# A change to a kernel

A Trainium2 kernel in raw Bass. Each change is traced through the code before it is run; then its result is given, and at the end why.

## The inputs

From the reference program:

~~~python
D_MODEL = 2048
BATCH = 1
SEQ = 256
DEPTH = 1
GRID_W = 64
CTX_LEN = 256
EPS = 1e-6
A_WIDTH = D_MODEL // 2
A_HEAD = 64
A_HEADS = A_WIDTH // A_HEAD
A_DECAY_RANK = 64
A_ICLR_RANK = 64
A_LN_EPS = 64e-5
B_WIDTH = D_MODEL // 2
B_HEADS = 4
B_KEY = B_WIDTH // 2
B_DK = B_KEY // B_HEADS
B_DV = B_WIDTH // B_HEADS
B_GATE_RANK = 16
B_GATE_NORM = 16.0
B_CHUNK = 64
IN_SIZES = (3 * A_WIDTH, A_WIDTH, 2 * A_DECAY_RANK, 2 * A_ICLR_RANK,
            B_KEY, B_KEY, B_WIDTH, B_WIDTH, 2 * B_GATE_RANK, D_MODEL, D_MODEL)
P_IN = 3 * A_WIDTH + A_WIDTH + 2 * A_DECAY_RANK + 2 * A_ICLR_RANK + 2 * B_KEY + 2 * B_WIDTH + 2 * B_GATE_RANK + 2 * D_MODEL
_first_inputs = first_inputs
_narrow_inputs = first_inputs
DEPTH_2 = 2
HEAD_DIM = 128
ROPE_THETA = 10000.0
NORM_EPS = 1e-6
A_HEADS_2 = 8
A_WIDTH_2 = A_HEADS_2 * HEAD_DIM
DIL_CONFIGS = ((128, 1), (512, 4), (2048, 16))
B_VDIM = 2 * HEAD_DIM
B_WIDTH_2 = B_HEADS * B_VDIM
Q_BLOCK = 128
C_HEADS = D_MODEL // HEAD_DIM
def setup_inputs(seed=0):
    out = dict(first_inputs(seed))
    for name, value in second_inputs(seed + 1).items():
        if name != "x":
            out[name + "_2"] = value
    return out
def setup_inputs(seed=0):
    import zlib
    import numpy as np
    out = dict(_drawn_inputs(seed))
    spreads = {}
    factors = {'norm_ab_2': 4.393, 'subln_ab_2': 8.0, 'norm_c_2': 8.0, 'final_norm_2': 2.84}
    for name, (base, spread) in spreads.items():
        noise = np.random.default_rng([zlib.crc32(name.encode()), seed]).standard_normal(out[name].shape)
        drawn = base * np.exp(spread * noise) if base else spread * noise
        out[name] = __import__('jax').numpy.asarray(drawn.astype(out[name].dtype))
    for name, factor in factors.items():
        out[name] = (out[name] * factor).astype(out[name].dtype)
    return out
~~~

## The kernel

This version passes the check below. Parts that the changes do not touch are left out, as marked.

~~~python
import itertools
import math
from contextlib import ExitStack
import concourse.bass as bass
from concourse import mybir
F32 = mybir.dt.float32
F32R = mybir.dt.float32r
ALU = mybir.AluOpType
ACT = mybir.ActivationFunctionType
AX = mybir.AxisListType
P = 128
T = 256
KT = 16
UK = 8
# ... lines 15 to 20 left out
PAIRS = 8
# ... lines 22 to 25 left out
U_MOD = 64
# ... lines 27 to 61 left out
def build(nc, stream, narrow, xT, par, pair_par, gk_w, consts, consts2, outT):
    ctx = ExitStack()
    with ctx:
# ... lines 65 to 83 left out
        class Count:
            def __init__(self, handle, base, per, trips):
                self.sem, self.base, self.end = handle, base, base + per * trips
            def wait(self, eng, value):
                eng.wait_ge(self.sem, value + self.base)
        def counts(phase, spec, trips):
            out = {}
            for word in spec.split():
                name, _, per = word.partition(":")
                if free:
                    handle, base = free.pop(0)
                else:
                    handle, base = sem(f"{phase}_{name}"), 1
                    fresh.append(handle)
                if "=" in name:
                    name, per = name.split("=")
                    out[name] = Count(handle, base, int(per), 1)
                else:
                    out[name] = Count(handle, base, int(per or 1), trips)
# ... lines 103 to 110 left out
        hi_done = sem("hi_done")
        lo_done = sem("lo_done")
        unit_used = sem("unit_used")
# ... lines 114 to 118 left out
        def wait_used(eng, s):
# ... lines 120 to 123 left out
            elif not isinstance(s, int) or s >= RING:
                eng.wait_ge(unit_used, s - (RING - 1))
        def split_hi(act, slot, s):
            if isinstance(s, int):
                rounds = s // RING + 1
            else:
                i, per, k = s
                rounds = i * (per // RING) + k // RING + 1
                s = i * per + k
# ... lines 133 to 136 left out
        def split_lo(pool, slot, s):
            if not isinstance(s, int):
                i, per, k = s
                s = i * per + k
            pool.wait_ge(hi_done, s + 1)
            wait_used(pool, s)
            nc.gpsimd.tensor_tensor(wlo[slot], raw[slot], whi[slot].bitcast(F32), ALU.subtract).then_inc(lo_done, 1)
        def mm_unit(pe, slot, s, out, sel, k0, first, last):
            pe.wait_ge(lo_done, s + 1)
            ins = None
            for k in range(UK):
                mh, ml = ahi[:, sel, k0 + k, :], alo[:, sel, k0 + k, :]
                nc.tensor.matmul(out, whi[slot][:, k, :], mh, start=first and k == 0, stop=False)
# ... lines 150 to 152 left out
        def mm_tile(pe, base, i, per, k, out, sel):
            mm_unit(pe, (base + k) % RING, i * per + (base + k), out, sel, 0, True, False)
            return mm_unit(pe, (base + k + 1) % RING, i * per + (base + k + 1), out, sel, UK, False, True)
# ... lines 156 to 159 left out
        def mm_wide(pe, slot, s, bank, hl, k0, first, last, tile_ready=None):
            pe.wait_ge(lo_done, s + 1)
            both_parts = ps[:, bank, :].rearrange("p (b t) -> p b t", b=2)
            ins = None
            for k in range(UK):
                if tile_ready is not None:
                    tile_ready(k0 + k)
                nc.tensor.matmul(both_parts, whi[slot][:, k, :], hl[:, :, k0 + k, :], start=first and k == 0, stop=False)
                ins = nc.tensor.matmul(ps[:, bank, 0:T], wlo[slot][:, k, :], hl[:, 0, k0 + k, :], start=False,
                                       stop=last and k == UK - 1)
            return ins.then_inc(unit_used, 1)
        def mm_wide_tile(pe, base, i, per, k, bank, hl):
            mm_wide(pe, (base + k) % RING, i * per + (base + k), bank, hl, 0, True, False)
            return mm_wide(pe, (base + k + 1) % RING, i * per + (base + k + 1), bank, hl, UK, False, True)
# ... lines 174 to 230 left out
        GROUPS, GU, GT = 8, U_MOD // 8, KT // 8
        LORA_LOAD = {3: (0, 1), 20: (2,), 26: (3,), 36: (S_PAIR,), 50: (S_PAIR + 1,)}
        NARROW_LOAD = {3: 0, 26: 1}
        LORA_AT = {GU * (k // GT + 1) + 4 + 2 * (k % GT): k for k in range(KT - GT - 1)}
        PIECE_AT = (46, 49, 52, 54, 57, 60)
# ... lines 236 to 239 left out
        def sp_lora_units(sp, m):
            for s in LORA_LOAD.get(m, ()):
                if s >= RING:
                    sp.wait_ge(lo_done, s - RING + 1)
# ... lines 244 to 256 left out
        def sp_mod(sp):
# ... lines 258 to 260 left out
            for n in range(2, 5):
                s = S_PAIR + n
                sp.wait_ge(lo_done, s - RING + 1)
# ... lines 264 to 266 left out
        def sp_loop(sp, base, n):
            with sp.Fori(0, n // RING) as i:
                for r in range(RING):
                    sp.wait_ge(lo_done, i * RING + (base + r - RING + 1))
# ... lines 271 to 286 left out
            nc.vector.tensor_scalar(small[:, 0:32], small[:, 32:64], 0.5, None, ALU.mult).then_inc(s_cond, 1)
        def pe_norm(pe, k):
            pe.wait_ge(s_sqd if k % 2 else s_sqa, k // 2 + 1)
            j = k % 4
            nc.tensor.matmul(ps[32 * j:32 * j + 32, 7, :], meanw[:, 0:32], sq[:, j], start=k < 4, stop=k >= KT - 4)\
                .then_inc(s_sqmm, 1)
        def pe_combine(pe):
            pe.wait_ge(s_part, 1)
            nc.tensor.matmul(ps[:, 5, :], meanw, part, start=True, stop=True).then_inc(s_comb, 1)
        def pe_turn(pe, q):
            pe.wait_ge(s_row, q + 1)
            if q:
                pe.wait_ge(s_gm, q)
            out = ps[:, 6, 0:4 * KT].rearrange("p (h g b c) -> p h g b c", h=2, g=GROUPS, b=2)
            nc.tensor.matmul(out[:, :, q, :, :], row[:, q % 2, :], pick, start=True, stop=True).then_inc(s_turn, 1)
        def pe_mod(pe):
            pe.wait_ge(s_cns, 16)
            for k in range(KT):
                pe_norm(pe, k)
            pe_combine(pe)
            pe.wait_ge(s_cond, 2)
            first = proj(pe, 0)
            for m in range(U_MOD):
                q, u = m // GU, m % GU
                if q >= 2 and u == 0:
                    pe.wait_ge(s_row, q - 1)
                pe.wait_ge(mraw_in[m % DEEP], (m // DEEP + 1) * 16)
                for b in range(2):
                    for j in range(4):
                        o = 512 * b + P * j
                        ins = nc.tensor.matmul(ps[32 * j:32 * j + 32, 1 - q % 2, 0:P], wide[:, 2 * u + b, :],
                                               mraw[m % DEEP][:, o:o + P],
                                               start=u == 0 and b == 0, stop=u == GU - 1 and b == 1)
                ins.then_inc(mod_used, 1)
                if q and u == 1:
                    pe_turn(pe, q - 1)
                if m in LORA_AT:
# ... lines 324 to 333 stand in the diff
            return first
        def act_row(act, q):
            act.wait_ge(mod_used, GU * (q + 1))
            if q >= 2:
                act.wait_ge(s_turn, q - 1)
            nc.scalar.activation(row[:, q % 2, :], ps[:, 1 - q % 2, 0:P], ACT.Copy).then_inc(s_row, 1)
        def act_hh(act, k):
            for s in range(2):
                act.wait_ge(s_xn, 2 * k + s + 1)
                nc.scalar.activation(ahi[:, s, k, :], xin[:, s, k, :], ACT.Identity, bias=mod_v[:, k, s:s + 1])\
                    .then_inc(s_hhi, 1)
        def dve_group_mod(dve, q):
            dve.wait_ge(s_turn, q + 1)
            bias = pv[:, PV["b_mod"]].unsqueeze(2).broadcast_to([P, 48, 2])
            rows = ps[:, 6, 0:4 * KT].rearrange("p (n c) -> p n c", c=2)
            g = pv[:, PV["norm_g"]].unsqueeze(2).broadcast_to([P, KT, 2])
            for half in range(2):
                n = slice(KT * half + GT * q, KT * half + GT * q + GT)
                nc.vector.tensor_tensor(mod_v[:, n, :], rows[:, n, :], bias[:, n, :], ALU.add).then_inc(s_mod, 1)
            dve.wait_ge(s_mod, 2 * q + 2)
            n, kk = slice(KT + GT * q, KT + GT * q + GT), slice(GT * q, GT * q + GT)
            nc.vector.scalar_tensor_tensor(gm_v[:, kk, :], mod_v[:, n, :], 1.0, g[:, kk, :], ALU.add, ALU.mult)\
                .then_inc(s_gm, 1)
            dve.wait_ge(s_gm, q + 1)
        def dve_xn(dve, k):
            for s in range(2):
                nc.vector.scalar_tensor_tensor(xin[:, s, k, :], xin[:, s, k, :], gm_v[:, k, s:s + 1],
                                               rstd[:, T * s:T * s + T], ALU.mult, ALU.mult).then_inc(s_xn, 1)
        def dve_hl(dve, k):
            for s in range(2):
                dve.wait_ge(s_xn, 2 * k + s + 1)
                dve.wait_ge(s_hhi, 2 * k + s + 1)
                nc.vector.scalar_tensor_tensor(alo[:, s, k, :], xin[:, s, k, :], mod_v[:, k, s:s + 1],
                                               ahi[:, s, k, :].bitcast(F32), ALU.add, ALU.subtract).then_inc(s_hlo, 1)
        def act_narrow(act, n):
            act.wait_ge(nraw_in[n], 16)
            nc.scalar.activation(nhi[:, n, 0:NW], nraw[n], ACT.Copy).then_inc(nhi_done, 1)
        def act_mod(act):
# ... lines 372 to 387 left out
            for q in range(GROUPS):
                act_row(act, q)
                for k in range(GT * q, GT * q + GT):
# ... lines 391 to 400 left out
        def dve_mod(dve):
# ... lines 402 to 407 left out
            for q in range(GROUPS):
# ... lines 409 to 411 left out
                for k in range(GT * q, GT * q + GT + 1):
                    if k < GT * q + GT:
                        dve_xn(dve, k)
                    if k > GT * q:
                        dve_hl(dve, k - 1)
                if q == 4:
                    dve.wait_ge(lo_done, S_PAIR)
# ... lines 419 to 423 left out
        def pe_lora(pe, kt):
# ... lines 425 to 436 left out
            pe.wait_ge(lo_done, 2 * half + 2)
# ... lines 438 to 470 left out
        turns = [area(1024).rearrange(dd, d=2) for _ in range(2)]
        halves = [area(512) for _ in range(2)]
# ... lines 473 to 492 left out
        decays = [area(16).rearrange("p (q d) -> p q d", d=2) for _ in range(2)]
# ... lines 494 to 501 left out
        params = [area(NPP) for _ in range(2)]
# ... lines 503 to 510 left out
        eye = cns[:, CN["eye"]]
        keep = cns[:, CN["keep"]]
        ORDER = ((4, 5, 6, 7, 0, 1, 2, 3), (7, 6, 5, 4, 3, 2, 1, 0))
        LEVELS = 5
        names = ("pst_in:16 hp:3 pad_k:2 pad_v:2 pad_r:1 conv_k:12 conv_v:12 conv_r:9 kk:1 kksq:1 "
                 "nrm_mm:1 lnn:1 rsn:1 kkn_ok:1 lora_mm:4 tw_ok:2 ta_ok:2 logw:1 cw:2 exps:2 ar_ok:4 dec_ok:3 "
                 "be1:1 be_ok:1 kd:1 kd2:1 ka_ok:1 rho_ok:1 bon1:1 bon_ok:1 zc:1 tz:1 z_ok:1 bonus_mm:1 bonp_ok:1 "
                 "prod_b:1 prod_a:1 prod_k:2 prod_q:2 ev_mb:2 ev_x1:2 ev_x:2 ev_mk:2 ev_q:2 "
                 "t_mm:10 xt_ev:10 y_mm:9 y_ev:9 x_mm:8 x_up:8 xtf_mm:1 xtf:2 "
                 "bt_mm:2 kt_mm:2 vt_mm:1 bt_ok:2 kt_ok:2 vt_ok:1 rhs_mm:8 rhs_ev:8 u_mm:8 u_ev:8 s_mm:7 st_ok:13 "
                 "kept:12 rho_mm:4 taken:7 out_mm:1 ys1:1 ys_ok:1 mean_mm:1 dev_ok:1 dsq:1 var_mm:1 lnv:1 rsv:1 y1:1 y2:1 pair_done:1 "
                 "kconst=3 pad_zero=3 headr=1 ksh:1 ksl:1 mh=7 ml=7 vh=7 ysq=7 bh:1 bl:1")
        R = counts("r", names, PAIRS)
        def pair_unit(j, n):
            return S_PAIR + j * U_PAIR + n
        def sp_pairs(sp):
            for i in range(PAIRS):
                if i < 2:
                    sp.dma_start(params[i], pair_par[i]).then_inc(R["pst_in"].sem, 16)
                for n in range(0 if i else 5, U_PAIR):
                    s = pair_unit(i, n)
                    sp.wait_ge(lo_done, s - RING + 1)
                    load_unit(sp, s % RING, U_BASE + s)
        def side(n):
            return slice(C * n, C * n + C)
        def quarter(n, d):
            return slice(C * n + H * d, C * n + H * d + H)
        def cell(h, a, b=0):
            o = (h * 4 + a * 2 + b) * C
            return slice(o, o + C)
        def chunk(c):
            return slice(C * c, C * c + C)
        H = C // 2
        def cell_x(d, h, a, e):
            o = (((h * 2 + a) * 2 + d) * 2 + e) * C
            return slice(o, o + C)
        def spaced(x, n):
# ... lines 548 to 560 stand in the diff
                if (k + 1) % per == 0:
                    yield
        def key_bank(j):
            return 1 if j else 5
# ... lines 565 to 571 stand in the diff
                pe.wait_ge(s_root, 1)
            yield from tile(0, ps[:, key_bank(j), :], both, 1)
            if j:
                R["bonp_ok"].wait(pe, j)
            yield from tile(2, ps[:, 0, 0:T], 0, 2)
            if j:
                R["pad_k"].wait(pe, 2 * j + 2)
            yield from tile(4, ps[:, 1, :], both, 1)
            R["lnn"].wait(pe, j + 1)
            yield from tile(6, ps[:, 0, 0:T], 0, 2)
        def gla_first(pe):
            R["pad_v"].wait(pe, 2 * PAIRS)
            for u in range(2):
                yield from pieces(pe, S_GLA + u, ps[:, 1, :], both, UK * u, 1)
            R["bonp_ok"].wait(pe, PAIRS)
            for n in range(2):
                for u in range(2):
                    yield from pieces(pe, S_GLA + 2 + 2 * n + u, ps[:, 0, T * n:T * n + T], 0, UK * u, 2)
            for u in range(2):
                yield from pieces(pe, S_GLA + 6 + u, ps[:, 2, :], both, UK * u, 1)
        def pe_lora_out(pe, j, a):
            for d in range(2):
                nc.tensor.matmul(ps[:, 6 + d, :], params[j % 2][side(d), PP_W2 + P * a:PP_W2 + P * a + P],
                                 LWA[side(d), a, :], start=True, stop=True).then_inc(R["lora_mm"].sem, 1)
        def head_sum(out, high, low):
            nc.tensor.matmul(out, headr, high, start=True, stop=False)
            return nc.tensor.matmul(out, headr, low, start=False, stop=True)
        def pe_knorm(pe, j):
            if not j:
                R["headr"].wait(pe, 1)
            R["ksl"].wait(pe, j + 1)
            R["pad_r"].wait(pe, j + 1)
            head_sum(ps[:, 0, :], key_hi, key_lo).then_inc(R["nrm_mm"].sem, 1)
        def both_ways(q):
            for d in range(2):
                c = ORDER[d][q]
                for h in range(2):
                    yield d, h, c // 2, c % 2, c // 4, c // 2 % 2, chunk(c)
        def cells():
            return itertools.product(range(2), range(2), range(2), range(2))
        FILL = ((2, 1, 1),) * 7 + ((2, 2, 0),)
        FILL_LAST = ((1, 1, 0),) * 8
# ... lines 614 to 621 stand in the diff
                    for c in range(8):
                        for h in range(2):
                            ins = nc.tensor.matmul(ps[side(c % 2), bank + h, cell(d, c // 4, c // 2 % 2)],
                                                   left[side(h), d, chunk(c)], right[side(h), d, chunk(c)],
                                                   start=True, stop=True)
                return ins
            def keys(h):
                for d in range(2):
                    for c in range(8):
                        ins = nc.tensor.matmul(ps[side(c % 2), 7, cell(d, c // 4, c // 2 % 2)],
                                               KA[side(h), d, chunk(c)], AL[side(h), d, chunk(c)], start=True, stop=True)
                ins.then_inc(R["prod_k"].sem, 1)
            def queries(h):
                for kind, vec in enumerate((BE, KA)):
                    for d in range(2):
                        for c in range(4):
                            o = ((d * 2 + kind) * 2 + c // 2) * C
                            ins = nc.tensor.matmul(ps[side(c % 2), 7, o:o + C], vec[side(h), d, chunk(c)],
                                                   RHO[side(h), d, chunk(c)], start=True, stop=True)
                ins.then_inc(R["prod_q"].sem, 1)
            def merged(lv, d):
                for h, a, e, b in cells():
                    o = (h * 2 + a) * H
                    ins = nc.tensor.matmul(ps[side(e), 2 + 2 * d + b, o:o + H], MB[side(b), d, cell(h, a, e)],
                                           halved(X[side(b), cell_x(d, h, a, e)], lv, d), start=True, stop=True)
                ins.then_inc(R["y_mm"].sem, 1)
            def merged_last():
                for h, a, e, b, d in itertools.product(range(2), repeat=5):
                    o, m, x = (h * 2 + a) * H, cell(h, a, e).start + H * (1 - d), cell_x(d, h, a, e).start + H * d
                    p = quarter(b, d)
                    ins = nc.tensor.matmul(ps[quarter(e, 1 - d), 2 + b, o:o + H], MB[p, d, m:m + H], X[p, x:x + H],
                                           start=True, stop=True)
                ins.then_inc(R["y_mm"].sem, 1)
            def grown(lv, d):
                for h, a, b, e in cells():
                    y = ((b * 2 + h) * 2 + a) * H
                    ins = nc.tensor.matmul(spaced(ps[side(b), 2 + 2 * d + e, :], lv)[:, :, h * 2 + a, :],
                                           XT[side(e), d, cell(h, a, b)],
                                           YY[side(e), d, y:y + H].rearrange("p (q m) -> p q m", m=1 << lv),
                                           start=True, stop=True)
                ins.then_inc(R["x_mm"].sem, 1)
            def grown_last():
                for h, a, b, e, d in itertools.product(range(2), repeat=5):
                    o, y = ((h * 2 + a) * 2 + b) * H, (h * 2 + a) * H
                    x = cell(h, a, b).start + H * (1 - d)
                    p = quarter(e, 1 - d)
                    ins = nc.tensor.matmul(ps[quarter(e, d), 4, o:o + H], YY5[p, b, y:y + H], XT[p, d, x:x + H],
                                           start=True, stop=True)
# ... lines 670 to 678 stand in the diff
            def turn(lv, d):
                if d:
                    R["xt_ev"].wait(pe, i * 10 + 1)
                elif i:
                    R["ys_ok"].wait(pe, i)
                for t in range(4):
                    ins = nc.tensor.transpose(ps[:, 6, P * t:P * t + P], X[:, P * (t * 2 + d):P * (t * 2 + d) + P], ident)
                ins.then_inc(R["t_mm"].sem, 1)
            def turned(vec):
                for t in range(4):
                    ins = nc.tensor.transpose(ps[:, 7, P * t:P * t + P], vec[:, P * t:P * t + P], ident)
                return ins
            def to_tokens(lv):
                if lv == 1:
                    turned(BE[:, 0, :]).then_inc(R["bt_mm"].sem, 1)
                elif lv == 2:
                    R["ev_mk"].wait(pe, i * 2 + 1)
                    turned(BE[:, 1, :]).then_inc(R["bt_mm"].sem, 1)
                elif lv == 3:
                    R["ev_mk"].wait(pe, i * 2 + 2)
                    turned(KA[:, 0, :]).then_inc(R["kt_mm"].sem, 1)
                elif lv == 4:
                    R["ev_q"].wait(pe, i * 2 + 1)
                    turned(KA[:, 1, :]).then_inc(R["kt_mm"].sem, 1)
                else:
                    R["ev_q"].wait(pe, i * 2 + 2)
                    R["conv_v"].wait(pe, i * 12 + 12)
                    turned(vc).then_inc(R["vt_mm"].sem, 1)
            def products(lv):
                if lv == 1:
                    R["bt_ok"].wait(pe, i * 2 + 1)
                    keys(0)
                elif lv == 2:
                    R["bt_ok"].wait(pe, i * 2 + 2)
                    keys(1)
                elif lv == 3:
                    R["kt_ok"].wait(pe, i * 2 + 1)
                    R["rho_ok"].wait(pe, i + 1)
                    queries(0)
                elif lv == 4:
                    R["kt_ok"].wait(pe, i * 2 + 2)
                    queries(1)
            R["be_ok"].wait(pe, i + 1)
            R["ar_ok"].wait(pe, i * 4 + 4)
            square(BE, AL, 2).then_inc(R["prod_b"].sem, 1)
            fill(1)
            square(AL, BE, 4).then_inc(R["prod_a"].sem, 1)
            fill(2)
            pe.addr_align(256, offset=100, max_nops=0)
            R["ka_ok"].wait(pe, i + 1)
            R["zc"].wait(pe, i + 1)
# ... lines 730 to 737 stand in the diff
                        R["ev_x"].wait(pe, i * 2 + d + 1)
                    else:
                        R["x_up"].wait(pe, i * 8 + (lv - 2) * 2 + d + 1)
                    merged(lv, d)
                if lv == 1:
                    turn(lv, 0)
                else:
                    turn_tiles(lv)
                fill(1)
                to_tokens(lv)
                if lv == 1:
                    turn(lv, 1)
# ... lines 750 to 759 stand in the diff
            R["x_up"].wait(pe, i * 8 + 8)
# ... lines 761 to 777 stand in the diff
                    ins = nc.tensor.matmul(ps[side(e), 2 + h, 0:C], MK[side(b), d, cell(h, a, e)], VT[side(b), tile, side(h)],
                                           start=True, stop=q == 0, skip_group_check=True)
                return ins
            fills = FILL if j < PAIRS else FILL_LAST
            R["vt_ok"].wait(pe, i + 1)
            taken_in(0).then_inc(R["rhs_mm"].sem, 1)
            if j < PAIRS:
                R["hp"].wait(pe, j * 3 + 3)
                pe_lora_out(pe, j, 0)
# ... lines 787 to 804 stand in the diff
                ins.then_inc(R["u_mm"].sem, 1)
                if q >= 4:
                    for d, h, tile, b, a, e, cols in both_ways(q):
                        ins = nc.tensor.matmul(ps[side(h), 6 + d, cols], old[side(h), d], RHO[side(h), d, cols],
                                               start=q == 4, stop=False, skip_group_check=True)
                    ins.then_inc(R["rho_mm"].sem, 1)
                if q < 7:
# ... lines 812 to 818 stand in the diff
                R["u_ev"].wait(pe, i * 8 + q + 1)
                if q < 7:
                    for d, h, tile, b, a, e, cols in both_ways(q):
                        ins = nc.tensor.matmul(ps[side(h), 4 + d, 0:C], BT[side(b), d, tile, side(h)], UU[side(b), side(h)],
                                               start=False, stop=True, skip_group_check=True)
# ... lines 824 to 830 stand in the diff
                        ins = nc.tensor.matmul(ps[side(h), 6 + d, cols], UU[side(b), side(h)], BKR5[side(b), h, 0, d, tile],
                                               start=False, stop=q == 7, skip_group_check=True)
                    if q == 7:
# ... lines 834 to 852 stand in the diff
                pass
            for i in range(PAIRS):
                feed = proj(pe, i + 1) if i + 1 < PAIRS else gla_first(pe)
                pe_inverse(pe, i, feed)
                pe_scan(pe, i, feed)
            return feed
        def image(bank):
            return ps[:, bank, 0:T].rearrange("p (y x) -> p y x", y=4)
        def act_hi(act, j, n):
            s = pair_unit(j, n)
            split_hi(act, s % RING, s)
        def act_tanh_w(act, j):
            if j:
                R["xtf"].wait(act, j * 2)
            for d in range(2):
                R["lora_mm"].wait(act, j * 4 + d + 1)
                nc.scalar.activation(turns[j % 2][:, d, :], ps[:, 6 + d, :], ACT.Tanh, bias=hpar[:, d:d + 1],
                                     scale=0.5).then_inc(R["tw_ok"].sem, 1)
        def act_tanh_a(act, j):
            for d in range(2):
                R["lora_mm"].wait(act, j * 4 + 2 + d + 1)
                nc.scalar.activation(TA[:, d, :], ps[:, 6 + d, :], ACT.Tanh, bias=hpar[:, 2 + d:3 + d],
                                     scale=0.5).then_inc(R["ta_ok"].sem, 1)
        def act_pad_k(act, j):
            act.wait_ge(unit_used, pair_unit(j, 2))
            if j:
                R["conv_v"].wait(act, j * 12)
            nc.scalar.activation(padk[:, 1:5, 1:65], image(key_bank(j)), ACT.Copy).then_inc(R["pad_k"].sem, 1)
            nc.scalar.activation(padc[:, 1:257], ps[:, key_bank(j), T:], ACT.Copy).then_inc(R["pad_k"].sem, 1)
        def act_pad_r(act, j):
            act.wait_ge(unit_used, pair_unit(j, 4))
            if j:
                R["conv_r"].wait(act, j * 9)
            nc.scalar.activation(padr[:, 1:5, 1:65], image(0), ACT.Copy).then_inc(R["pad_r"].sem, 1)
        def act_pad_v(act, j):
            act.wait_ge(unit_used, pair_unit(j, 6))
# ... lines 889 to 918 left out
        def act_var_ln(act, i, bank=0):
            R["var_mm"].wait(act, i + 1)
            nc.scalar.activation(yrs, ps[:, bank, T:], ACT.Ln, bias=kst_[:, 1:2]).then_inc(R["lnv"].sem, 1)
        def act_var_exp(act, i):
            R["lnv"].wait(act, i + 1)
            nc.scalar.activation(yrs, yrs, ACT.Exp, scale=-0.5).then_inc(R["rsv"].sem, 1)
        def act_inverse(act, i):
# ... lines 926 to 941 left out
            act.wait_ge(unit_used, pair_unit(i, 8))
# ... lines 943 to 1066 left out
        def pool_pairs(pool):
# ... lines 1068 to 1071 left out
            pool.wait_ge(lo_done, pair_unit(1, 1))
            with pool.Fori(0, PAIRS - 1) as i:
                for k in range(U_PAIR):
                    split_lo(pool, pair_unit(1, 1 + k) % RING, (i, U_PAIR, pair_unit(1, 1 + k)))
            for n in range(1, LEAD):
                split_lo(pool, pair_unit(PAIRS, n) % RING, pair_unit(PAIRS, n))
        def dve_lo(dve, j, n):
            s = pair_unit(j, n)
# ... lines 1080 to 1082 left out
            nc.vector.tensor_tensor(low, raw[s % RING], high.bitcast(F32), ALU.subtract).then_inc(lo_done, 1)
# ... lines 1084 to 1087 left out
        def conv(dve, j, pad, ctx_pad, out, done, ready, weights):
            R[ready[0]].wait(dve, ready[1])
            n = 9 if ctx_pad is None else 12
            ox = out[:, 0:T].rearrange("p (y x) -> p y x", y=4)
            for k in range(9):
# ... lines 1093 to 1096 left out
                else:
                    R[done].wait(dve, j * n + (k if ctx_pad is None else k + max(0, min(k - 1, 3))))
                    nc.vector.scalar_tensor_tensor(ox, win, w, ox, ALU.mult, ALU.add).then_inc(R[done].sem, 1)
                yield
                if ctx_pad is not None and 1 <= k <= 3:
# ... lines 1102 to 1109 left out
                    yield
        def dve_half(dve, j):
            pp = params[j % 2]
            R["pst_in"].wait(dve, j * 16 + 16)
            if j:
                R["ta_ok"].wait(dve, j * 2)
# ... lines 1116 to 1128 left out
        def dve_conv_k(dve, j):
            yield from conv(dve, j, padk, padc, kc, "conv_k", ("pad_k", j * 2 + 2), params[j % 2][:, PP["k"]:PP["k"] + 9])
        def dve_conv_r(dve, j):
            yield from conv(dve, j, padr, None, rc, "conv_r", ("pad_r", j + 1), params[j % 2][:, PP["r"]:PP["r"] + 9])
        def dve_conv_v(dve, j):
            if j:
                R["vt_mm"].wait(dve, j)
            yield from conv(dve, j, padk, padc, vc, "conv_v", ("pad_v", j * 2 + 2), params[j % 2][:, PP["v"]:PP["v"] + 9])
# ... lines 1137 to 1147 left out
        def dve_beta(dve, j):
            R["kkn_ok"].wait(dve, j + 1)
            R["ta_ok"].wait(dve, j * 2 + 2)
# ... lines 1151 to 1219 left out
        def go(gen, n):
            for _ in range(n):
                next(gen, None)
        def dve_inverse(dve, i, conv_v):
# ... lines 1224 to 1241 left out
            masked(MB, 2, 0, strict, "ev_mb")
            masked(MB, 3, 1, strict, "ev_mb")
# ... lines 1244 to 1264 left out
            for lv in range(1, LEVELS):
                for d in range(2):
                    R["y_mm"].wait(dve, i * 9 + (lv - 1) * 2 + d + 1)
                    nc.vector.tensor_tensor(YY[:, d, 0:T].rearrange("p (b c t) -> p b c t", b=2, c=4),
                                            ps[:, 2 + 2 * d:4 + 2 * d, 0:P].rearrange("p b (c t) -> p b c t", c=4),
                                            merge[:, lv - 1, d].unsqueeze(1).unsqueeze(1).broadcast_to([P, 2, 4, H]),
                                            ALU.mult).then_inc(R["y_ev"].sem, 1)
# ... lines 1272 to 1277 left out
                if lv == 3:
                    R["bh"].wait(dve, i + 1)
                    nc.vector.tensor_tensor(sum_lo, bon, sum_hi.bitcast(F32), ALU.subtract).then_inc(R["bl"].sem, 1)
# ... lines 1281 to 1294 left out
            nc.vector.tensor_copy(YY5, ps[:, 2:4, 0:P]).then_inc(R["y_ev"].sem, 1)
# ... lines 1296 to 1298 left out
            for d, rows in enumerate((last[:, 1, C - 1:C], last[:, 0, 0:1])):
                xt = halved(XT[:, d, :], LEVELS, 1 - d)
                nc.vector.scalar_tensor_tensor(xt, ps[:, 4, 0:T].rearrange("p (c t) -> p c t", t=H), rows, xt,
                                               ALU.mult, ALU.add).then_inc(R["xtf"].sem, 1)
# ... lines 1303 to 1398 left out
        zg = area(512)
        sqg = area(512)
        rsg = area(256)
        DEC = area(16).rearrange("p (d c) -> p d c", d=2)
        SUF = area(16).rearrange("p (d c) -> p d c", d=2)
        gkw_all, gkw, gbias = kck, pad0[:, 0:256], pad0[:, 256:260]
        gmask = cns[:, CN["gmask"]].rearrange("p (d t) -> p d t", d=2)
        names = ("gw_in=16 gw_ok:2 gk_mm:2 vf_ok:2 gabs:2 gexp:1 gln:1 gl1:2 gl2:1 gc:2 dif:2 eq:1 ekn:1 eks:1 dec:2 "
                 "qd_ok:1 ki_ok:1 ks_ok:1 att_mm:1 at_ok:2 vt_mm:1 vt_ok:1 kst_mm:1 kst_ok:1 ds_mm:4 "
                 "suf:4 st_ok:8 o_step:3 o_mm:1 tz:2 z_ok:2 sq:1 ms_mm:1 lns:1 rs:1 y1:2 head_done:1 const=6")
        free.extend(((mod_used, U_MOD), (s_sqa, KT // 2), (s_sqd, KT // 2), (s_sqmm, KT), (s_xn, 2 * KT),
                     (s_hhi, 2 * KT), (s_hlo, 2 * KT), (s_turn, GROUPS), (s_row, GROUPS), (s_mod, 2 * GROUPS), (s_gm, GROUPS), (s_par, 16), (s_cns, 16),
                     (nhi_done, 2), (nlo_done, 2), (narrow_used, 1), (s_silu, 1), (s_cond, 3), (s_ms, 2), (s_part, 1), (s_comb, 1), (s_root, 1),
                     (s_rstd, 1), (s_lcp, 3), (s_pads, 1), (s_masks, 16)))
        free.extend((handle, U_MOD // DEEP * 16) for handle in mraw_in)
        free.extend((handle, 16) for handle in s_x + nraw_in)
        retire(R)
        G = counts("g", names, GH)
        y16 = W[:, 0:KT * T].rearrange("p (k t) -> p k t", k=KT)
        Y_PARTS = (slice(0, 4), slice(4, 8), slice(8, 12), slice(12, 14), slice(14, 16))
        def q_held(i):
            return ps[:, 4, T:] if i else ps[:, 0, 0:T]
        def z_held(i, n):
            return ps[:, 0, T:] if i == 0 and n == 0 else ps[:, 4, T * n:T * n + T]
        def y_high(act, n):
            k = Y_PARTS[n]
            nc.scalar.activation(ahi[:, 1, k, :], y16[:, k, :], ACT.Copy).then_inc(M["yhi"].sem, 1)
        def y_low(dve, n):
            k = Y_PARTS[n]
            M["yhi"].wait(dve, n + 1)
            nc.vector.tensor_tensor(alo[:, 1, k, :], y16[:, k, :], ahi[:, 1, k, :].bitcast(F32), ALU.subtract)\
                .then_inc(M["ylo"].sem, 1)
        def pe_gates(pe, i):
            G["gw_ok"].wait(pe, 2 * i + 2)
            for d in range(2):
                nc.tensor.matmul(ps[:, 5 + d, :], gkw[0:32, P * d:P * d + P], LG[:, :], start=True, stop=True)\
# ... lines 1435 to 1441 stand in the diff
            pe_gates(pe, 0)
            R["ys_ok"].wait(pe, PAIRS)
            nc.tensor.matmul(ps[:, 3, 0:T], headw, ysum, start=True, stop=True).then_inc(R["mean_mm"].sem, 1)
            fill(4)
            R["dsq"].wait(pe, PAIRS)
            nc.tensor.matmul(ps[:, 3, T:], headw, ytmp, start=True, stop=True).then_inc(R["var_mm"].sem, 1)
            for _ in feed:
                pass
            R["lnv"].wait(pe, PAIRS)
        def pe_gla(pe, feed):
            for i in range(GH):
                def tile(k, out, sel):
                    mm_tile(pe, S_GLA, i, U_GLA, k, out, sel)
                def next_v(u):
                    s = S_GLA + (i + 1) * U_GLA + u
                    mm_unit(pe, s % RING, s, ps[:, 1, :], both, UK * u, u == 0, u == 1)
                if i == 0:
                    pe_gla_first(pe, feed)
                else:
                    G["z_ok"].wait(pe, 2 * i)
                    tile(2, q_held(i), 0)
                    tile(4, ps[:, 4, 0:T], 0)
                    G["st_ok"].wait(pe, 8 * i)
                    pe_gates(pe, i)
                    tile(6, ps[:, 2, :], both)
                tile(8, ps[:, 3, :], both)
                G["qd_ok"].wait(pe, i + 1)
                G["ki_ok"].wait(pe, i + 1)
                if i:
                    G["lns"].wait(pe, i)
                for d in range(2):
                    for c in range(2):
                        t = slice(P * c, P * c + P)
                        ins = nc.tensor.matmul(ps[:, 7, (2 * d + c) * P:(2 * d + c) * P + P], KI[:, d, t], QD[:, d, t],
                                               start=True, stop=True)
                ins.then_inc(G["att_mm"].sem, 1)
# ... lines 1478 to 1799 left out
        def sp_merge(sp):
            with sp.Fori(0, KT // 2) as i:
                for r in range(2 * U_MERGE):
                    sp.wait_ge(lo_done, i * (2 * U_MERGE) + (S_MERGE + r - RING + 1))
# ... lines 1804 to 1860 left out
        S = {}
        def out_phase(name, base, gate, hl, ready, gain, width, split, act_then):
# ... lines 1863 to 1866 left out
            def pe_(pe):
                if base == S_OUT1:
                    M["mix"].wait(pe, KT - 1)
                def body(i, first=False):
                    for u in range(2):
                        for n in range(2):
                            if u == 0 and not first:
                                done.wait(pe, i * 2 + n - 1)
                            k = base + 2 * u + n
                            mm_wide(pe, k % RING, i * RING + k, bank + n, hl, UK * u, u == 0, u == 1,
                                    tile_ready=(lambda t: ready(pe, t)) if first else None)
# ... lines 1878 to 1882 left out
            def act_(act):
# ... lines 1884 to 1907 left out
                for i in range(KT // 2):
                    for k, n in ((3, 0), (4, 1), (5, None), (6, None)):
                        if base != S_OUT3 or i * RING + k < last:
                            hi(i, k)
                        if n is not None:
# ... lines 1913 to 2079 left out
        def head_phase(name, base, heads, maskname, y0, out, ready, scale, pe_between, residual):
# ... lines 2081 to 2083 left out
            def pe_(pe):
                def unit(i, k, k0):
                    mm_wide(pe, (base + k) % RING, i * U_HEAD + (base + k), 0, acts[:, :, 0], k0, k0 == 0, k0 > 0)
# ... lines 2087 to 2159 left out
            def dve_(dve):
                def body(i, first=False):
                    if not first:
# ... lines 2163 to 2173 left out
                    if first and residual:
# ... lines 2175 to 2231 left out
        def diff_phase(name, base, heads, y0, scale):
# ... lines 2233 to 2239 left out
            def pe_(pe):
                def unit(i, k, k0):
                    mm_wide(pe, (base + k) % RING, i * U_DIFF + (base + k), 0, acts[:, :, 0], k0, k0 == 0, k0 > 0)
                def body(i, more):
                    def tile(k):
                        mm_wide_tile(pe, base, i, U_DIFF, k, k // 2 % 4, acts[:, :, 0])
                    def wide(k, k0):
                        mm_wide(pe, (base + k) % RING, i * U_DIFF + (base + k), 3, acts[:, :, 0], k0, k0 == 0, k0 > 0)
# ... lines 2248 to 2436 left out
        pe_out3, act_out3, pool_out3, dve_out3, _ = out_phase("out3", S_OUT3, False, acts[:, :, 1],
# ... lines 2438 to 2450 left out
        def _(sp):
# ... lines 2452 to 2460 left out
        def _(pool):
# ... lines 2462 to 2472 left out
        def _(act):
# ... lines 2474 to 2488 left out
        def _(dve):
# ... lines 2490 to 2509 left out
        def _(pe):
# ... lines 2511 to 2561 left out
def kernel(x, c, ctx, c_ctx, w_mod, b_mod, norm_g, w_in, conv_w, a_w0, a_w2, a_a0, a_a2, a_k_k, a_k_a,
# ... lines 2563 to 2566 left out
    from concourse.bass_utils import run_bass_kernel_spmd
# ... lines 2568 to 2629 left out
~~~

## The check

Each version is built for the chip and then run in the instruction-level simulator with its race detector on. The run must end, and the outputs must be finite and agree with the reference within bounds. A version can fail by a data race, a semaphore race, a deadlock, NaN or inf, wrong values, a read of memory that it has not written, or a refusal by the build. The simulator fills memory that was never written with NaN and refuses most reads of bytes that still belong to an earlier tile.

## Change 1, to the kernel above

~~~diff
--- before.py
+++ after.py
@@ -324,10 +324,12 @@
                     pe_lora(pe, LORA_AT[m])
                 if m in PIECE_AT:
                     next(first)
-            next(first)
+                    next(first)
+            for _ in range(2):
+                next(first)
             pe_turn(pe, GROUPS - 1)
             pe_lora(pe, KT - GT - 1)
-            for _ in range(len(PIECE_AT) + 1, KT - GT):
+            for _ in range(2 * len(PIECE_AT) + 2, 2 * (KT - GT)):
                 next(first)
             for k in range(KT - GT, KT):
                 pe_lora(pe, k)
@@ -548,13 +550,18 @@
             return x.rearrange("p (q g m) -> p q g m", g=16, m=1 << n)
         def halved(x, n, d):
             return x.rearrange("p (q two m) -> p q two m", two=2, m=1 << n)[:, :, d, :]
-        def pieces(pe, s, out, sel, k0, per):
+        def pieces(pe, s, out, sel, k0, per, waited=False, then=None):
             high, low = parts_of(s)
-            pe.wait_ge(lo_done, s + 1)
+            if not waited:
+                pe.wait_ge(lo_done, s + 1)
             for k in range(UK):
                 mh, ml = ahi[:, sel, k0 + k, :], alo[:, sel, k0 + k, :]
                 nc.tensor.matmul(out, high[:, k, :], mh, start=k0 + k == 0, stop=False)
+                if k == UK - 1 and then is not None:
+                    pe.wait_ge(lo_done, then + 1)
                 nc.tensor.matmul(out, high[:, k, :], ml, start=False, stop=False)
+                if (k + 1) % per == 0:
+                    yield
                 ins = nc.tensor.matmul(out, low[:, k, :], mh, start=False, stop=k0 + k == KT - 1)
                 if k == UK - 1:
                     ins.then_inc(unit_used, 1)
@@ -565,7 +572,8 @@
         def proj(pe, j):
             def tile(n, out, sel, per):
                 for u in range(2):
-                    yield from pieces(pe, pair_unit(j, n + u), out, sel, UK * u, per)
+                    yield from pieces(pe, pair_unit(j, n + u), out, sel, UK * u, per, waited=n > 0 and u == 0,
+                                      then=pair_unit(j, n + 2) if u and n < 6 else None)
             if j:
                 R["pad_v"].wait(pe, 2 * j)
             else:
@@ -614,8 +622,11 @@
         def pe_inverse(pe, i, feed):
             AL, RHO = turns[i % 2], halves[i % 2].rearrange(dd, d=2)
             X = turns[1 - i % 2].rearrange("p d t -> p (d t)")
-            def fill(n):
-                for _ in range(n):
+            def fill(n, due=None):
+                for m in range(n):
+                    next(feed, None)
+                    if due is not None and m == n - 1:
+                        due()
                     next(feed, None)
             def square(left, right, bank):
                 for d in range(2):
@@ -670,9 +681,9 @@
                 ins.then_inc(R["xtf_mm"].sem, 1)
             def turn_tiles(lv):
                 R["xt_ev"].wait(pe, i * 10 + 2 * lv - 2)
-                if lv == 2 and i:
-                    R["lnv"].wait(pe, i)
                 for d, t, b in itertools.product(range(2), range(4), range(2)):
+                    if lv == 2 and i and (d, t, b) == (0, 0, 1):
+                        R["lnv"].wait(pe, i)
                     o, x = C * (4 * d + t), P * (t * 2 + d)
                     ins = nc.tensor.transpose(ps[:, (6, 0)[b], o:o + C], X[side(b), x:x + P], ident[side(b), side(b)])
                 ins.then_inc(R["t_mm"].sem, 2)
@@ -730,8 +741,7 @@
             if i:
                 R["ml"].wait(pe, i)
                 head_sum(ps[:, 0, 0:T], sum_hi, sum_lo).then_inc(R["mean_mm"].sem, 1)
-            fill(2)
-            R["ev_mb"].wait(pe, i * 2 + 2)
+            fill(2, lambda: R["ev_mb"].wait(pe, i * 2 + 2))
             for lv in range(1, LEVELS):
                 for d in range(2):
                     if lv == 1:
@@ -750,10 +760,11 @@
                     if i:
                         R["dsq"].wait(pe, i)
                         head_sum(ps[:, 0, T:], sum_hi, sum_lo).then_inc(R["var_mm"].sem, 1)
-                fill(1)
+                fill(1, lambda: R["y_ev"].wait(pe, i * 9 + (lv - 1) * 2 + 1))
                 R["xt_ev"].wait(pe, i * 10 + lv * 2)
                 for d in range(2):
-                    R["y_ev"].wait(pe, i * 9 + (lv - 1) * 2 + d + 1)
+                    if d:
+                        R["y_ev"].wait(pe, i * 9 + (lv - 1) * 2 + 2)
                     grown(lv, d)
                 products(lv)
             fill(1)
@@ -761,17 +772,19 @@
             merged_last()
             turn_tiles(LEVELS)
             to_tokens(LEVELS)
-            fill(2)
+            fill(2, lambda: R["bl"].wait(pe, i + 1))
             R["xt_ev"].wait(pe, i * 10 + 10)
-            R["bl"].wait(pe, i + 1)
             head_sum(ps[:, 0, 0:T], sum_hi, sum_lo).then_inc(R["bonus_mm"].sem, 1)
             R["y_ev"].wait(pe, i * 9 + 9)
             grown_last()
         def pe_scan(pe, i, feed):
             j = i + 1
             AL, RHO = turns[i % 2], halves[i % 2].rearrange(dd, d=2)
-            def fill(n):
-                for _ in range(n):
+            def fill(n, due=None):
+                for m in range(n):
+                    next(feed, None)
+                    if due is not None and m == n - 1:
+                        due()
                     next(feed, None)
             def taken_in(q):
                 for d, h, tile, b, a, e, cols in both_ways(q):
@@ -787,18 +800,20 @@
             for q in range(8):
                 old = ST[:, q % 2]
                 if q:
-                    R["taken"].wait(pe, i * 7 + q)
+                    if not fills[q - 1][2]:
+                        R["taken"].wait(pe, i * 7 + q)
                     R["st_ok"].wait(pe, i * 13 + 2 * q - 1)
                     for d, h, tile, b, a, e, cols in both_ways(q):
                         ins = nc.tensor.matmul(ps[side(e), 2 + h, 0:C], AL[side(h), d, cols], old[side(h), d],
                                                start=False, stop=True, skip_group_check=True)
                     ins.then_inc(R["rhs_mm"].sem, 1)
-                fill(fills[q][0])
-                if q == 4 and j < PAIRS:
-                    R["ta_ok"].wait(pe, j * 2 + 2)
+                if q == 0:
+                    fill(fills[q][0], lambda: R["xtf"].wait(pe, i * 2 + 2))
+                elif q == 4 and j < PAIRS:
+                    fill(fills[q][0], lambda: R["ta_ok"].wait(pe, j * 2 + 2))
+                else:
+                    fill(fills[q][0])
                 R["rhs_ev"].wait(pe, i * 8 + q + 1)
-                if q == 0:
-                    R["xtf"].wait(pe, i * 2 + 2)
                 for d, h, tile, b, a, e, cols in both_ways(q):
                     ins = nc.tensor.matmul(ps[side(b), 2 + h, C:2 * C], XT[side(e), d, cell(h, a, b)], RR[side(e), side(h)],
                                            start=True, stop=True)
@@ -812,7 +827,7 @@
                     for d, h, tile, b, a, e, cols in both_ways(q):
                         nc.tensor.matmul(ps[side(h), 4 + d, 0:C], KTK[side(b), d, tile, side(h)], VT[side(b), tile, side(h)],
                                          start=True, stop=False, skip_group_check=True)
-                fill(fills[q][1])
+                fill(fills[q][1], (lambda: R["rho_mm"].wait(pe, i * 4 + 4)) if q == 7 else None)
                 if q == 1 and j < PAIRS:
                     R["tw_ok"].wait(pe, j * 2 + 2)
                     pe_lora_out(pe, j, 1)
@@ -824,7 +839,8 @@
                     ins.then_inc(R["s_mm"].sem, 1)
                     taken_in(q + 1).then_inc(R["taken"].sem, 1)
                 if q >= 4:
-                    R["rho_mm"].wait(pe, i * 4 + q - 3)
+                    if q < 7:
+                        R["rho_mm"].wait(pe, i * 4 + q - 3)
                     for d, h, tile, b, a, e, cols in both_ways(q):
                         nc.tensor.matmul(ps[side(h), 6 + d, cols], VT[side(b), tile, side(h)], BKR5[side(b), h, 1, d, tile],
                                          start=False, stop=False, skip_group_check=True)
@@ -834,19 +850,19 @@
                         ins.then_inc(R["out_mm"].sem, 1)
                 if q == 2 and j < PAIRS:
                     pe_knorm(pe, j)
-                fill(fills[q][2])
+                fill(fills[q][2], (lambda: R["taken"].wait(pe, i * 7 + q + 1)) if q < 7 else None)
         def pe_pairs(pe, first):
-            for _ in range(2):
+            for _ in range(4):
                 next(first)
             R["hp"].wait(pe, 3)
             pe.wait_ge(s_lcp, 1)
             pe_lora_out(pe, 0, 0)
-            for _ in range(4):
+            for _ in range(8):
                 next(first)
             pe.wait_ge(s_lcp, 2)
             R["tw_ok"].wait(pe, 2)
             pe_lora_out(pe, 0, 1)
-            for _ in range(14):
+            for _ in range(28):
                 next(first)
             pe_knorm(pe, 0)
             for _ in first:
@@ -1435,7 +1451,7 @@
                     .then_inc(G["gk_mm"].sem, 1)
         def pe_gla_first(pe, feed):
             def fill(n):
-                for _ in range(n):
+                for _ in range(2 * n):
                     next(feed)
             fill(4)
             R["ys1"].wait(pe, PAIRS)
~~~

### Trace

1. The diff, in order.
- `pe_mod`: each `next(first)` is doubled, and the tail range becomes `range(2*6+2, 28)`.
- `pieces`: a second `yield` goes before the low matmul. `waited` drops the opening `lo_done` wait, and `then` waits for a later unit on the last k.
- `proj`: sets those flags.
- `fill` in `pe_inverse` and `pe_scan`: two nexts per count, with an optional `due` wait before the last one.
- `turn_tiles`: the `lnv` wait moves after the first transpose (banks 6 and 0).
- Waits on `ev_mb`, `y_ev`, `bl`, `xtf`, `ta_ok`, `rho_mm` and `taken` move into fills.
- `pe_pairs` counts become 4, 8 and 28. The `pe_gla_first` fill is doubled.

2. Yield counts. With per=1 a unit of UK=8 gave 8 yields and now gives 16; with per=2 it gave 4 and now gives 8. `proj` is 16+8+16+8 = 48 old steps, now 96. In `pe_mod` the old sum is 6+1+7 = 14. The new one is 12+2+len(range(14,28)) = 12+2+14 = 28. `pe_pairs` takes 4+8+28 = 40, which is 2*20, then drains. Each old boundary is therefore an even yield, after the low matmul.

3. Feed in the pair loop. `pe_inverse` fills 1+2+2+4*2+1+2 = 16 old steps, and FILL gives 7*4+4 = 32, so 48 in all. FILL_LAST gives 16, so `gla_first` is at 32 of 16+16+16 = 48 when `pe_gla_first` takes over. That code calls `next(feed)` with no default. Both the yields and the calls double, so a StopIteration would need the old count to overrun too.

4. Does any matmul change place? Nothing but `due()` runs between the two nexts of a fill, and every `due` is only a wait. In `pe_mod` the pairs are adjacent. The PE matmul and transpose stream is thus identical: banks, start flags and accumulation groups keep their order. The faults left are a lost order (a wait moved later or dropped) and a deadlock (a wait moved earlier).

5. Dropped opening waits. `waited` is true for n=2,4,6 with u=0. The covering wait is `then=pair_unit(j, n+2) if u and n < 6` in tiles n=0,2,4: units 2, 4 and 6. For n=2,u=0 the unit is `pair_unit(j,2)`, and the wait `then + 1` was for exactly `pair_unit(j,2)+1` on the same PE queue. Units 1, 3, 5, 7 and 0 keep their own waits. `gla_first` uses the defaults. Every read of `high` and `low` is still behind its count.

6. `lnv`, the one wait moved later. The product order gives (0,0,0), then (0,0,1). The first writes `(6, 0)[0]` = bank 6 and the second bank 0. `act_var_ln` reads `ps[:, bank, T:]` with bank=0 by default, so the transpose ahead of the wait touches another bank. Bank 6 itself is guarded by `R["xt_ev"].wait(pe, i * 10 + 2 * lv - 2)`, which stays first. The first bank 0 write is behind `lnv`.

7. `taken`. Take i=0. In iteration q=0, `taken_in(1)` increments to 1, then `fill(1, taken.wait(0*7+1))`. At q=1 the dropped wait was `i*7+1`: same value, now earlier and after its increment. At q=6 it is 7, and q=7 has fills[6][2]=1, so that one is dropped too. With FILL_LAST the third entry is 0: `fill(0, due)` never calls `due`, but `if not fills[q - 1][2]` keeps the old wait. At i=7, q=7 this waits 56, the last total of 7*8. The lambda is called within its own iteration, so q is current.

8. `rho_mm`. At q=7 the wait for i*4+4 follows the increment `ins.then_inc(R["rho_mm"].sem, 1)` of that iteration. fills[7][1] is 2 or 1, so `due` runs. For q=4..6 the old wait remains. The increment precedes the wait on one queue, so no circle.

9. The other due waits, by old piece number. Inverse: 1; 2,3; 4,5; 6,7; 8,9; 10,11; 12,13; 14; 15,16. `ev_mb` sits in piece 5 and `y_ev` in 7, 9, 11 and 13. Units end at pieces 8 and 16, so none of those holds back a `unit_used` increment. The squares feeding `ev_mb` and the `merged` feeding `y_ev` are issued earlier. `ta_ok` (piece 34) and `xtf` (piece 18) also cross no unit end. `xtf_mm` comes from `grown_last`, before the scan; the `ta_ok` producer's `pe_lora_out(pe, j, 1)` was at q=1. For j=PAIRS the q=4 branch is a plain fill, as the old condition had it.

10. `bl` does cross one: it is waited in piece 16, before the low matmul that raises `unit_used` for unit 1. Could DVE need that increment first? DVE writes `bl` in `if lv == 3`, before its lv=4 `y_ev`. PE has already waited for the lv=4 `y_ev` before `grown(4, d)`. DVE issues in order, so `bl` was past its own `bh` wait by then. No circle.

11. The early `lo_done` waits are the heavier question. In piece 16 PE now waits for unit 2 of pair j before raising `unit_used` for unit 1, and before `bonus_mm`, `xtf_mm` and `taken_in(0)`. `act_pad_k` waits `unit_used >= pair_unit(j, 2)`, that is, for unit 1. If ACT split unit 2's high only after `act_pad_k`, or after work hanging on `bonus_mm`, both would stop. The same form recurs for unit 4 in piece 24 (`act_pad_r`) and unit 6 in piece 40 (`act_pad_v`). Pair 0 has it ahead of `pe_lora_out(pe, 0, 0)`.

12. What closes it? The ring does not block: `split_hi` for s needs unit s-RING, an older one. The load needs `lo_done` for s-RING+1, also older. Pool's loop holds only `split_lo` calls, starting at `pair_unit(1, 1)`, one unit ahead of pair 1's own first. After the loop it runs `range(1, LEAD)` units beyond, which points to ACT splitting several units ahead of PE. The places of `act_hi` and `dve_lo` in their queues are left out, so this stays possible but is not shown.

13. Instruction count before `addr_align(..., max_nops=0)` at i=0: each `then` wait replaces one opening wait, and the later moved waits keep their number. No new operand, buffer or dtype appears.

14. Weighing. Data order is kept everywhere, and values cannot change with an identical matmul stream. The only open danger is a deadlock in step 11, which needs ACT to trail by a whole unit; the ring and the visible lead speak against it. The riskiest new access is the first matmul of unit 2 without its own wait, closed by `pe.wait_ge(lo_done, then + 1)`. The forecast is a pass, with deadlock as the alternative.

Verdict before the run: it passes the check (chance of passing: 80 in 100).

### Result

The version passed the check.

## Why change 1 passed

A near version failed with a data race:

~~~text
RaceCondition: Single-core race (core 0)
WRITE(whi0) without proper synchronization with prior op READ(whi0) which is PE instruction #704, but this WRITE is only synchronized with PE instructions through #699.
Prior Instruction I-8175 :  PE Matmult out=[dt.float32@ps_set+2560:[[4096, 128], [1, 512]]] in=[dt.float32r@acts_set+9984:[[16384, 128], [4096, 2], [1, 256]], dt.float32r@whi0_set+896:[[1024, 128], [1, 128]]] start_tensor_calc=False stop_tensor_calc=False tile_size=(128, 128) tile_position=(0, 0) 
[cut]
~~~

From that version to this one:

~~~diff
--- before.py
+++ after.py
@@ -325,8 +325,10 @@
                 if m in PIECE_AT:
                     next(first)
-            next(first)
+                    next(first)
+            for _ in range(2):
+                next(first)
             pe_turn(pe, GROUPS - 1)
             pe_lora(pe, KT - GT - 1)
-            for _ in range(len(PIECE_AT) + 1, KT - GT):
+            for _ in range(2 * len(PIECE_AT) + 2, 2 * (KT - GT)):
                 next(first)
             for k in range(KT - GT, KT):
~~~

The second `yield` doubles the steps in `pieces`, so every consumer must double or the PE stream moves. In `pe_mod` the passing kernel took 6 + 1 + 7 = 14 steps. The new lines take 12 + 2 + 14 = 28, ending after the same low matmul, before the last `pe_lora` calls. Elsewhere `fill` is doubled, and only waits enter between its two steps.

The near version left `pe_mod` at 14 half steps, which end after the low matmul of k=6 in pair 0's first unit. The k=7 matmuls then come after the last `pe_lora`, at the start of `pe_pairs`. The message names such a read: offset 2560 is bank 5, `key_bank(0)`; `whi0_set+896` is k=7; `acts_set+9984` fits the `alo` half at k=7. Nothing ordered the rewrite of `whi0` behind that read, PE instruction #704: the writer was ordered only through #699. Likely #699 belongs to the last `pe_lora`. The body of `pe_lora` and part of `wait_used` are left out, so which wait was met is not shown.

The deciding rule is inferred from the code and the message: a release count protects a slot only while PE issues the units' reads in the assumed order. The doubled lines in `pe_mod` restore that order.

On a chip. No chip run of this version is shown, and a pass in the simulator leaves that open.

The trace in hindsight. The forecast was right. Steps 2 and 4 decided it: 12+2+len(range(14,28)) is 28, twice the old 14, and nothing but a wait enters between paired steps, so the PE matmul stream is unchanged. They cover exactly what the near version got wrong, though the trace did not name the slot reuse that a shifted stream would expose.

Step 12 rested on left-out lines: the places of `act_hi` and `dve_lo` were inferred from Pool's lead. The pass settles, for the simulator, the doubt in steps 11 and 12: waiting for unit 2, 4 or 6 before raising `unit_used` closes no circle.

To carry over. When a generator that feeds matmuls into other phases gets more yields per unit, recount the steps at every consumer, since slot releases by count rely on where each unit's last read falls among the other users of the ring.
